# A change to a kernel

A Trainium2 kernel in raw Bass. Each change is traced through the code before it is run; then its result is given, and at the end why.

## The inputs

From the reference program:

~~~python
D_MODEL = 1024
BATCH = 1
SEQ = 256
DEPTH = 2
D_MIX = D_MODEL
HEAD_DIM = 64
A_HEADS = 6
A_DIM = A_HEADS * HEAD_DIM
IDX_HEADS = 4
IDX_DIM = 64
TOPK_MAX = 256
Q_BLOCK = 128
B_HEADS = 6
B_DK = 64
B_DV = 64
B_DIM = B_HEADS * B_DV
HGRN_CHUNK = 64
C_GROUPS = 4
C_DIM = D_MIX - A_DIM - B_DIM
C_GROUP_DIM = C_DIM // C_GROUPS
C_CHUNK = 128
ROPE_THETA = 10000.0
F_DENSE = 2816
N_EXPERTS = 8
TOP_K = 2
F_EXPERT = 3584
N_DENSE = (DEPTH + 1) // 2
N_MOE = DEPTH // 2
EPS = 1e-6
IN_WIDTHS = (A_DIM, HEAD_DIM, HEAD_DIM, IDX_HEADS * IDX_DIM, IDX_DIM, IDX_HEADS, B_HEADS * B_DK, B_HEADS * B_DK, B_HEADS * B_DV, B_HEADS * B_DV, 2 * C_DIM)
IN_DIM = sum(IN_WIDTHS)
N_HEADS = 16
HEAD_DIM_2 = D_MODEL // N_HEADS
HD = N_HEADS * HEAD_DIM_2
ROT_DIM = HEAD_DIM_2 // 4
ROPE_THETA_2 = 500000.0
N_KV_GROUPS = 2
HEADS_PER_GROUP = N_HEADS // N_KV_GROUPS
CMP_LEN = 32
CMP_STRIDE = 16
CMP_HIDDEN = 256
SLC_LEN = 64
SLC_TOPK = 16
WIN = 512
D_FF = 2816
CONV_W = 3
RMS_EPS = 1e-6
def setup_inputs(seed=0):
    out = dict(first_inputs(seed))
    for name, value in second_inputs(seed + 1).items():
        if name != "x":
            out[name + "_2"] = value
    return out
def setup_inputs(seed=0):
    import zlib
    import numpy as np
    out = dict(_drawn_inputs(seed))
    spreads = {}
    factors = {'hgrn_out_norm': 5.776,
     'gmlp_vnorm_g': 6.969,
     'gmlp_vnorm_b': 5.397,
     'gmlp_b_s': 8.0,
     'a_norm_2': 4.771,
     'a_b_f_2': 2.905,
     'a_q_gain_2': 8.0,
     'a_k_gain_2': 7.431,
     'kv_norm_2': 8.0,
     'kc_pe_2': 8.0,
     'vc_pe_2': 62.87,
     'kc_gain_2': 22.422,
     'ks_gain_2': 8.0,
     'kw_gain_2': 8.0,
     'b_norm_2': 8.0,
     'b_b_gate_2': 47.689,
     'b_q_gain_2': 8.0,
     'f_norm_2': 2.732,
     'f_conv_b_2': 5.722}
    for name, (base, spread) in spreads.items():
        noise = np.random.default_rng([zlib.crc32(name.encode()), seed]).standard_normal(out[name].shape)
        drawn = base * np.exp(spread * noise) if base else spread * noise
        out[name] = __import__('jax').numpy.asarray(drawn.astype(out[name].dtype))
    for name, factor in factors.items():
        out[name] = (out[name] * factor).astype(out[name].dtype)
    return out
~~~

## The kernel

This version passes the check below. Parts that the changes do not touch are left out, as marked.

~~~python
from contextlib import ExitStack, contextmanager
import numpy as np
import concourse.bass as bass
from concourse import mybir
F32 = mybir.dt.float32
F32R = mybir.dt.float32r
I32 = mybir.dt.int32
U32 = mybir.dt.uint32
ALU = mybir.AluOpType
ACT = mybir.ActivationFunctionType
AX = mybir.AxisListType
P = 128
D = 1024
KC = D // P
T = 256
TB = T // P
HD = 64
EPS = 1e-6
NEG = -1e30
GONE = -3e38
# ... lines 21 to 28 left out
HEADS2 = 16
FA_DIM = 3 * D + HEADS2
# ... lines 31 to 34 left out
FG = 512
# ... lines 36 to 40 left out
LEVELS = 7
# ... lines 42 to 49 left out
C_IOTA = C_INV2 + 8
C_E = C_IOTA + P
C_LM = C_E + (LEVELS + 2) * P
C_END = C_LM + LEVELS * P
# ... lines 54 to 87 left out
        for kind, nh, W, turn in parts:
# ... lines 89 to 105 left out
class Counts:
    def __init__(self, eng):
        self.eng, self.waited, self.signalled, self.turns = eng, {}, {}, []
# ... lines 109 to 113 left out
    def got(self, sem, k=1):
        self.waited[sem] = self.waited.get(sem, 0) + k
        return self._value(self.waited[sem], sem)
    def sent(self, sem, k=1):
        self.signalled[sem] = self.signalled.get(sem, 0) + k
        return self._value(self.signalled[sem], sem)
    @contextmanager
    def loop(self, n, rates):
        before = (dict(self.waited), dict(self.signalled))
# ... lines 123 to 131 left out
def build(nc, a, consts, out):
    with ExitStack() as ctx:
        def semaphore(name):
            return ctx.enter_context(nc.semaphore(name))
# ... lines 136 to 167 left out
        w_used = semaphore("w_used")
# ... lines 169 to 172 left out
        root_in = semaphore("root_in")
        root_out = semaphore("root_out")
# ... lines 175 to 179 left out
        att_trcopied = semaphore("att_trcopied")
# ... lines 181 to 195 left out
        lf_abs = semaphore("lf_abs")
        lf_exp = semaphore("lf_exp")
        lf_ln = semaphore("lf_ln")
# ... lines 199 to 222 left out
        lin_evac = semaphore("lin_evac")
# ... lines 224 to 233 left out
        heads_ready = semaphore("heads_ready")
# ... lines 235 to 243 left out
        spatial = semaphore("spatial")
        router_logits = semaphore("router_logits")
        router_rows = semaphore("router_rows")
# ... lines 247 to 252 stand in the diff
        kc_normed = semaphore("kc_normed")
        dve_step = semaphore("dve_step")
        stored = semaphore("stored")
# ... lines 256 to 272 left out
        with nc.sbuf_tensor("raw", [P, RAW, SLOT], F32) as raw:
# ... lines 274 to 278 left out
        with nc.sbuf_tensor("cond_wide", [P, KC, P], F32) as cond_wide, nc.sbuf_tensor("gate_sums", [P, D], F32) as gate_sums:
# ... lines 280 to 282 left out
        X = sb("X", [P, TB, D])
        Zf = sb("Z", [P, TB * FA_DIM])
        mix = sb("mix", [P, TB, D])
        const = sb("const", [P, C_END])
        small = sb("small", [P, 704])
        lp = sb("lp", [P, 576])
        arena = sb("arena", [P, 11520])
        ps = ctx.enter_context(nc.psum_tensor("ps", [P, 8, 512], F32))
        ident = const[:, C_ID:C_ID + P]
        ones = const[:, C_M01 + P:C_M01 + 2 * P]
        def zrows(width):
            return Zf[:, 0:TB * width].rearrange("p (b n) -> p b n", b=TB)
# ... lines 295 to 311 left out
        stat_a = sm(32)
        stat_b = sm(32)
# ... lines 314 to 337 left out
        fa_logf = sm(32, b=2)
        fa_c = sm(32, b=2)
# ... lines 340 to 356 left out
        ar.at = a1
        h_QK = ar(1536)
        h_W = ar(1536, i=2)
        ar.at = a1 + 6144
# ... lines 361 to 365 left out
        h_t3 = Cut(arena, 9472)(384, b=1)
        h_lb = Cut(arena, 10752)(768, b=2)
        h_O = Cut(arena, a1)(768, b=2)
        h_sq = Cut(arena, a1 + 768)(768, b=2)
        ar.at = a1 + 3072
# ... lines 371 to 374 left out
        ar.at = 0
# ... lines 376 to 379 left out
        b2 = ar.at
        attP2 = ar(1024)
        attT2 = ar(1024)
# ... lines 383 to 388 stand in the diff
        ar(1024)
        nqT = [ar(512), ar(512)]
        attP2c, attT2c = ar(1024), ar(1024)
        ar.at = b2
# ... lines 393 to 396 left out
        ar.at = b2
# ... lines 398 to 429 left out
        both = [("heads", 4, 66, None)] * 2
# ... lines 431 to 446 left out
        ar.at = a1
# ... lines 448 to 462 left out
        qg, kg = lp[:, 0:64], lp[:, 64:128]
        bf_b = lp[:, 128:144]
# ... lines 465 to 470 left out
        def linear_slots(w, n):
            got = []
            for f0 in range(0, n, FG):
                nf = min(FG, n - f0)
                nk = KC if nf <= FG // 2 else KC // 2
                got += [(nk, nf, rows(w, c, nk, f0, nf)) for c in range(0, KC, nk)]
            return got
        block = ctx.enter_context(nc.Block())
        def linears():
            s = {}
            for l in range(2):
                for half in range(2):
                    s[f"ada{l}{half}"] = linear_slots(a["w_ada"][l, :, half * 3 * D:(half + 1) * 3 * D], 3 * D)
                s[f"in{l}"] = linear_slots(a["w_in"][l], IN_DIM)
                s[f"out{l}"] = linear_slots(a["w_out"][l], D)
                s[f"own{l}"] = s[f"ada{l}0"][8:]
                s[f"ada{l}0"] = s[f"ada{l}0"][:8]
# ... lines 488 to 493 stand in the diff
                w = a[f"{n}c_w1_2"]
                s[f"{n}c"] = [(8, 256, rows(w, 0, 8, 0, 256)), (8, 256, rows(w, 8, 8, 0, 256))]
            s["nsa_in"] = linear_slots(a["b_w_in_2"][0], NSA_DIM)
            s["nsa_out"] = linear_slots(a["b_w_out_2"][0], D)
# ... lines 498 to 500 left out
        ORDER = ["ada00", "own0", "in0", "ada01", "out0", "gate0", "ffn0", "ada10", "own1", "in1", "ada11", "out1", "gate1", "over", "moe",
                 "fa_in", "fa_out", "conv0", "kv", "nsa_in", "kc", "vc", "nsa_out", "conv1"]
# ... lines 503 to 509 left out
        LEN, BASE = [], {}
# ... lines 511 to 525 left out
        def _(sp):
# ... lines 527 to 529 left out
            def load(src, nk, nf):
# ... lines 531 to 534 left out
                dst = raw[:, r, 0:nk * nf].rearrange("p (k f) -> p k f", k=nk)
                sp.dma_start(dst, src).then_inc(raw_full[r], 16)
# ... lines 537 to 591 left out
            sp.dma_start(out[0].rearrange("(b p) n -> p b n", p=P), X[:, :, :]).then_inc(stored, 16)
            sp.wait_ge(stored, 16)
        @block.gpsimd
        def _(pool):
            counts = Counts(pool)
            got, sent = counts.got, counts.sent
            def load(dst, src, sem, **how):
                pool.dma_start(dst, src, **how).then_inc(sem, 16)
# ... lines 600 to 665 left out
        def _(act):
# ... lines 667 to 681 left out
            def upto(k):
                while n[0] <= min(k, stop[0] - 1):
                    split()
            def linear(name):
                upto(BASE[name] + len(SL[name]) - 1 + HI - 1)
# ... lines 687 to 738 left out
            def square_sums(src):
                for b in range(TB):
                    act.wait_ge(x_ready, got(x_ready))
                    act.activation(H[:, b, :], src[:, b, :], ACT.Square, accum_out=sumsq[:, b:b + 1]).then_inc(sumsq_ready, 1)
            def root(x, times=1):
                for _ in range(times):
                    act.wait_ge(root_in, got(root_in))
                    act.activation(x, x, ACT.Sqrt).then_inc(root_out, 1)
# ... lines 747 to 750 left out
            def attend(at, bufs, Ts, places_of, heads=()):
                heads = iter(heads)
                def exps(i):
                    _, nh, W = at.parts[i]
                    s = at.nth[i]
                    act.wait_ge(att_centred, at.scored(i))
                    for h in range(nh):
                        x = bufs[s % 3][:, h * 256:h * 256 + W]
                        last = act.activation(x, x, ACT.Exp, bias=negmax[:, s % 4, h:h + 1],
                                              accum_out=rowsum[:, s % 4, h:h + 1])
                    last.then_inc(att_exp, 1)
                def copies(i):
                    kind, nh, W = at.parts[i]
                    s = at.nth[i]
                    found = ps[:, 6:8, :].rearrange("p k n -> p (k n)")
                    act.wait_ge(att_tr, at.all(i))
                    if kind == "heads":
                        dst, last_use = next(heads)
                        if last_use is not None:
                            act.wait_ge(att_scores, at.scored(last_use))
                        act.activation(dst[0:W, :], found[0:W, 0:nh * T], ACT.Copy).then_inc(att_trcopied, 1)
                        return
                    if s >= 2:
                        act.wait_ge(att_out, at.scored(i) - 2)
                    kw = min(W, P)
                    n_cols = nh * ((W + P - 1) // P) * P
                    act.activation(Ts[s % 2][0:kw, 0:n_cols], found[0:kw, 0:n_cols], ACT.Copy).then_inc(att_trcopied, 1)
                def out_high(i):
                    act.wait_ge(att_out, at.scored(i))
                    o = at.outs(i) - 1
                    hi, _ = places_of(i)
                    act.activation(hi, ps[:, 2 + o % 2, 0:at.parts[i][1] * HD].rearrange("p (k t) -> p k t", t=P),
                                   ACT.Copy).then_inc(att_high, 1)
                n = len(at.parts)
                for i in range(at.lead):
                    copies(i)
                for k in range(n + 5):
                    if 0 <= k - 1 < n and at.parts[k - 1][0] != "heads":
                        exps(k - 1)
                    if at.lead <= k - 3 < n:
                        copies(k - 3)
                    if k >= 5 and at.last[k - 5]:
                        out_high(k - 5)
            def copy_heads(dst, banks, rows_):
                act.wait_ge(heads_tr, got(heads_tr))
                for k, (bank, w) in enumerate(banks):
                    act.activation(dst[0:rows_, 512 * k:512 * k + w], ps[0:rows_, bank, 0:w], ACT.Copy).then_inc(heads_sb, 1)
# ... lines 798 to 831 left out
            def cond_columns():
                act.wait_ge(cond_ready, got(cond_ready))
                act.activation(xT_hi[:, 0:4, :].rearrange("p a (b m) -> p (a b) m", b=2),
                                         condT.unsqueeze(2).to_broadcast([P, KC, P]), ACT.Copy).then_inc(cond_hi, 1)
# ... lines 836 to 846 left out
            def whole_sums(l, groups):
                for g in groups:
                    act.wait_ge(w_used, whole_slot(l, 2 * g + 1) + 1)
                    dst = gate_sums[:, 512 * g - 2048:512 * g - 1536] if g >= 4 else arena[:, 512 * g:512 * g + 512]
                    act.activation(dst, ps[:, WHOLE_BANKS[g], :], ACT.Copy).then_inc(ada_sums, 1)
            def log_of_sigmoid(t):
                act.wait_ge(lf_abs, got(lf_abs))
                act.activation(t, t, ACT.Exp, scale=-1.0).then_inc(lf_exp, 1)
                act.wait_ge(lf_exp, sent(lf_exp))
                act.activation(t, t, ACT.Ln, bias=ones[:, 0:1]).then_inc(lf_ln, 1)
            for l in range(2):
# ... lines 858 to 877 left out
                act.activation(h_kk, z[:, :, BF:BF + BD], ACT.Sigmoid, scale=-1.0).then_inc(kk_ready, 1)
# ... lines 879 to 883 left out
                act.wait_ge(lin_evac, 10 + 12 * l)
# ... lines 885 to 890 left out
                for level in range(LEVELS + 1):
                    act.wait_ge(decay_sum, got(decay_sum))
                    if level >= 2:
                        act.wait_ge(level_prod, (LEVELS + 2) * l + level)
# ... lines 895 to 923 left out
                        act.wait_ge(w_hi_ready, split_by_now + MOE_SLOTS)
                    stop[0] = len(LEN)
                    experts(main_pass, BASE["moe"])
# ... lines 927 to 935 stand in the diff
            def conv_layer(name):
                act.wait_ge(conv_tr, got(conv_tr))
# ... lines 938 to 942 left out
            linear("kv")
            to_columns(bank=4)
            root(stat_a[:, 0:8])
# ... lines 946 to 957 left out
            act.activation(zn[:, :, D:NSA_DIM], zn[:, :, D:NSA_DIM], ACT.Sigmoid).then_inc(gates_sig, 1)
# ... lines 959 to 976 left out
        def _(pe):
# ... lines 978 to 990 left out
            def linear(name, blocks=TB, cond=False, between={}):
                f = gi = 0
                slots = SL[name]
                i = 0
                while i < len(slots):
                    nk, nf, _ = slots[i]
                    per = KC // nk
                    if gi >= 2:
                        pe.wait_ge(lin_evac, got(lin_evac))
                    for part in range(per):
                        hi, lo = slot(nk)
                        for k in range(nk):
                            c = part * nk + k
                            for b in range(blocks):
                                if cond:
                                    xh, xl = (x[:, c // 2, c % 2 * P:c % 2 * P + P] for x in (xT_hi, xT_lo))
                                else:
                                    xh, xl = (x[:, c, b * P:(b + 1) * P] for x in (xT_hi, xT_lo))
                                last = three(ps[:, 2 * (gi % 2) + b, 0:nf], xh, xl, hi[:, k, :], lo[:, k, :],
                                             c == 0, c == KC - 1)
                        last.then_inc(w_used, 1)
                    if gi in between:
                        between[gi]()
                    i += per
                    gi += 1
                got(lin_evac, min(2, gi))
# ... lines 1017 to 1033 left out
            def turns(n_, bank):
                for _ in range(n_):
                    pe.matmul(ps[:, bank, :], ident, const[:, 0:FG], start=True, stop=True)
            def to_columns(src, first=0, bank=0, blocks=True, beside=None):
                for b in range(TB):
                    if b == 0 or blocks:
                        pe.wait_ge(rows_ready, got(rows_ready))
                    for k in range(first // 2, 4):
                        for c in range(max(first, 2 * k), 2 * k + 2):
                            last = pe.transpose(ps[:, bank + k, (c % 2) * T + b * P:(c % 2) * T + (b + 1) * P],
                                                src[:, b, c * P:(c + 1) * P], ident)
                        if b == TB - 1:
                            last.then_inc(tr_psum, 1)
                if beside:
                    beside()
                pe.wait_ge(xT_ready, got(xT_ready, 4 - first // 2))
            def attend(at, bufs, Ts, ops):
                def transposed(i):
                    kind, nh, W = at.parts[i]
                    if i:
                        pe.wait_ge(att_trcopied, at.all(i - 1))
                    if kind == "heads":
                        rows_of = ops[i]
                        for h in range(nh):
# ... lines 1058 to 1065 left out
                    for c in range(nch):
                        for h in range(nh):
                            u = (c * 2 + h % 2) * (nh // 2) + h // 2
# ... lines 1069 to 1072 left out
                def scores(i):
                    q, k, _, heads = ops[i]
                    _, nh, W = at.parts[i]
# ... lines 1076 to 1084 left out
                def sums(i):
                    v = ops[i][2]
                    _, nh, W = at.parts[i]
# ... lines 1088 to 1094 left out
                    n_v, shared = nh // 2, len(v) == 1
                    for parity in range(2):
                        out_ = ps[HD * parity:HD * parity + HD, 2 + o % 2, :]
                        for j in range(1 if shared else n_v):
                            w = n_v * P if shared else P
                            for c in range(nch):
                                x = ((c * 2 + parity) * n_v + j) * P
                                last = pe.matmul(out_[:, j * P:j * P + w], v[0 if shared else 2 * j + parity](c),
                                                 Ts[s % 2][0:kw, x:x + w], start=at.first[i] and c == 0,
                                                 stop=at.last[i] and c == nch - 1)
                    last.then_inc(att_out, 1)
                n = len(at.parts)
                for i in range(at.lead):
                    transposed(i)
                for k in range(n + 4):
                    if at.lead <= k - 3 < n:
                        transposed(k - 3)
                    if k < n and at.parts[k][0] != "heads":
                        scores(k)
                    if 0 <= k - 4 < n and at.parts[k - 4][0] != "heads":
# ... lines 1115 to 1225 left out
            for l in range(2):
# ... lines 1227 to 1232 left out
                def head_columns():
                    pe.wait_ge(heads_ready, got(heads_ready))
# ... lines 1235 to 1239 left out
                linear(f"in{l}", between={0: lambda: pe.wait_ge(own_gate_taken, 2 * l + 2), 4: head_columns})
                pe.wait_ge(heads_sb, got(heads_sb, 4))
                for b in range(TB):
                    W = (b + 1) * P
# ... lines 1244 to 1248 left out
                pe.wait_ge(lin_evac, got(lin_evac, 0))
# ... lines 1250 to 1273 left out
                def products(level):
                    W = h_W[:, level % 2, :]
# ... lines 1276 to 1332 left out
                else:
# ... lines 1334 to 1344 left out
                    turns(3, 6)
                    tri = const[:, C_E + (LEVELS + 1) * P:C_E + (LEVELS + 2) * P]
                    pe.wait_ge(chosen_places, got(chosen_places))
                    pe.matmul(ps[:, 5, 0:8], tri, chosen[:, 0, :], start=True, stop=True)
                    pe.matmul(ps[:, 5, 8:16], ones, chosen[:, 0, :], start=True, stop=False)
                    pe.matmul(ps[:, 5, 8:16], tri, chosen[:, 1, :], start=False, stop=True)
                    pe.matmul(ps[:, 5, 16:24], ones, chosen[:, 0, :], start=True, stop=False)
                    pe.matmul(ps[:, 5, 16:24], ones, chosen[:, 1, :], start=False, stop=True).then_inc(places, 1)
                    turns(6, 6)
# ... lines 1354 to 1358 left out
                        pe.wait_ge(w_used, ROUTED)
                        pe.sem_inc(w_used, MOE_SLOTS)
                        pe.wait_ge(w_used, ROUTED + MOE_SLOTS)
# ... lines 1362 to 1375 stand in the diff
            def fa_blocks(hb, copied):
                qT, kT = qTb[hb % 2], kTb[hb % 2]
                return [(lambda h, b=b: qT[0:66, h * T + b * P:h * T + (b + 1) * P],
                         lambda h, b=b: kT[0:66, h * T:h * T + (b + 1) * P],
                         [lambda c, h=h: z[:, c, 2 * D + (4 * hb + h) * HD:2 * D + (4 * hb + h + 1) * HD]
                          for h in range(4)], copied)
                        for b in range(TB)]
            attend(fa, fa_bufs, fa_T, fa_rows(0) + fa_rows(1) + fa_blocks(0, 1) + fa_rows(2) + fa_blocks(1, 3) +
                   fa_rows(3) + fa_blocks(2, 7) + fa_blocks(3, 11))
            linear("fa_out")
            def conv_layer(l):
                pe.wait_ge(ld_conv, 32 * (l + 1))
                for j in range(4):
                    last = pe.transpose(ps[:, 7, j * 44:(j + 1) * 44], conv_rows[0:44, j, :], ident[0:44, 0:44])
                last.then_inc(conv_tr, 1)
                pe.wait_ge(conv_sb, got(conv_sb))
                turns(4, 5)
# ... lines 1393 to 1395 left out
            turns(5, 2)
            to_columns(H)
            linear("kv")
# ... lines 1399 to 1408 left out
            def key_columns():
                pe.wait_ge(heads_ready, got(heads_ready))
# ... lines 1411 to 1435 left out
            pe.wait_ge(lin_evac, got(lin_evac, 0))
# ... lines 1437 to 1450 left out
            pe.wait_ge(heads_ready, got(heads_ready))
# ... lines 1452 to 1470 left out
        def _(dve):
# ... lines 1472 to 1475 left out
            def split():
# ... lines 1477 to 1481 left out
                dve.tensor_tensor(w_lo[:, k % RAW, 0:LEN[k]], raw[:, k % RAW, 0:LEN[k]],
                                  w_hi[:, k % HI, 0:LEN[k]].bitcast(F32), ALU.subtract).then_inc(w_lo_ready, 1)
                n[0] += 1
            def upto(k):
                while n[0] <= min(k, stop[0] - 1):
                    split()
            def step(ins):
                ins.then_inc(dve_step, 1)
                dve.wait_ge(dve_step, sent(dve_step))
            def tt(o, x, y, op):
                step(dve.tensor_tensor(o, x, y, op))
            def ts(o, x, s1, op0, s2=None, op1=None):
                if op1 is None:
                    step(dve.tensor_scalar(o, x, s1, None, op0))
                else:
                    step(dve.tensor_scalar(o, x, s1, s2, op0, op1))
# ... lines 1498 to 1505 stand in the diff
                    upto(BASE[name] + i + per - 1 + (ahead if i + per == len(slots) else 2))
                    dve.wait_ge(w_used, BASE[name] + i + per)
# ... lines 1508 to 1514 stand in the diff
                for k in range(first // 2, 4):
                    c = max(first, 2 * k)
                    dve.wait_ge(xT_hi_ready, got(xT_hi_ready))
                    dve.tensor_tensor(xT_lo[:, c:2 * k + 2, :],
                                      ps[:, bank + k, :].rearrange("p (k t) -> p k t", k=2)[:, c - 2 * k:2, :],
                                      xT_hi[:, c:2 * k + 2, :].bitcast(F32), ALU.subtract).then_inc(xT_ready, 1)
            def inv_root(o, x, width, overlapped=None):
                ts(o, x, 1.0 / width, ALU.mult, EPS, ALU.add)
                dve.reciprocal(o, o).then_inc(root_in, 1)
                dve.wait_ge(root_in, sent(root_in))
                if overlapped:
                    overlapped()
                dve.wait_ge(root_out, got(root_out))
            gains = [0]
            def inv_rms():
                dve.wait_ge(sumsq_ready, got(sumsq_ready, 2))
                inv_root(rstd, sumsq, D)
# ... lines 1532 to 1537 left out
            def norm_rows(adaptive):
                scale = mod[:, 1, :] if adaptive else gain
# ... lines 1540 to 1551 left out
            def gain_taken():
                beat().then_inc(gain_free, 1)
                dve.wait_ge(gain_free, sent(gain_free))
            def into_rows(z):
                def evac(gi, bank, f, nf):
                    step(dve.tensor_copy(z[:, 0, f:f + nf], ps[:, bank, 0:nf]))
                    dve.tensor_copy(z[:, 1, f:f + nf], ps[:, bank + 1, 0:nf]).then_inc(lin_evac, 1)
                    dve.wait_ge(lin_evac, sent(lin_evac))
                return evac
            def into_residual(gate):
                def evac(gi, bank, f, nf):
# ... lines 1563 to 1573 left out
                    beat().then_inc(lin_evac, 1)
                    dve.wait_ge(lin_evac, sent(lin_evac))
                return evac
            mods = [0]
            def condition():
                beat().then_inc(cond_ready, 1)
# ... lines 1580 to 1583 left out
                dve.tensor_tensor(xT_lo[:, 0:4, :].rearrange("p a (b m) -> p (a b) m", b=2), cb, xT_hi[:, 0:4, :].rearrange("p a (b m) -> p (a b) m", b=2).bitcast(F32), ALU.subtract).then_inc(cond_cols, 1)
                dve.wait_ge(cond_cols, sent(cond_cols))
            def ada(name):
                flat = arena[:, 0:3 * D]
                bias = flat if name == "ada00" else bias_late
                def evac(gi, bank, f, nf):
# ... lines 1590 to 1592 left out
                    dve.tensor_tensor(flat[:, f:f + nf], bias[:, f:f + nf], ps[:, bank, 0:nf], ALU.add).then_inc(lin_evac, 1)
                    dve.wait_ge(lin_evac, sent(lin_evac))
                def rows_in_memory():
                    dve.wait_ge(ld_x, 16)
                    beat().then_inc(x_ready, 2)
# ... lines 1598 to 1601 left out
                between = {2: inv_rms, 3: rows_of_norm}
# ... lines 1603 to 1614 left out
            def first_angles():
# ... lines 1616 to 1620 left out
                beat().then_inc(angles_ready, 1)
                dve.wait_ge(angles_ready, sent(angles_ready))
            def second_angles():
# ... lines 1624 to 1630 left out
                beat().then_inc(angles_ready, 1)
                dve.wait_ge(angles_ready, sent(angles_ready))
            def beat():
                return dve.tensor_copy(tick[:, 1:2], tick[:, 0:1])
# ... lines 1635 to 1657 left out
            def attend(at, bufs, places_of, ops):
                def maxima(i):
                    _, nh, W = at.parts[i]
                    mask = ops[i][0]
                    s = at.nth[i]
                    dve.wait_ge(att_scores, at.scored(i))
                    if s >= 3:
                        dve.wait_ge(att_tr, at.all(at.scored_part(s - 3)))
                    for h in range(nh):
                        dve.tensor_tensor_reduce(
                            out=bufs[s % 3][:, h * 256:h * 256 + W],
                            in0=ps[:, 4 * (1 - s % 2) + h % 2, (h // 2) * 256:(h // 2) * 256 + W], in1=mask,
                            scale=HD ** -0.5, scalar=GONE, op0=ALU.add, op1=ALU.max,
                            accum_out=rowmax[:, s % 4, h:h + 1]).then_inc(dve_step, 1)
                    dve.wait_ge(dve_step, sent(dve_step, nh))
                    dve.tensor_scalar(negmax[:, s % 4, 0:nh], rowmax[:, s % 4, 0:nh], -1.0, None,
                                      ALU.mult).then_inc(att_centred, 1)
                def scaled(i):
                    kind, nh, W = at.parts[i]
                    _, weight, kept = ops[i]
                    s = at.nth[i]
                    total, inverse = rowsum[:, s % 4, 0:nh], rinv[:, s % 4, 0:nh]
                    dve.wait_ge(att_exp, at.scored(i))
                    x = bufs[s % 3][:, 0:nh * 256].rearrange("p (h w) -> p h w", h=nh)[:, :, 0:W]
                    if kind == "few":
                        tt(x, x, kept.unsqueeze(1).to_broadcast([P, nh, W]), ALU.mult)
                        step(dve.tensor_reduce(total, x, AX.X, ALU.add))
                        ts(total, total, 1.0, ALU.max)
                    step(dve.reciprocal(inverse, total))
                    if weight is not None:
                        tt(inverse, inverse, weight, ALU.mult)
                    dve.tensor_tensor(x, x, inverse.unsqueeze(2).to_broadcast([P, nh, W]), ALU.mult).then_inc(att_scaled, 1)
                def out_low(i):
                    o = at.outs(i) - 1
                    hi, lo = places_of(i)
                    dve.wait_ge(att_high, at.outs(i))
                    dve.tensor_tensor(lo, ps[:, 2 + o % 2, 0:at.parts[i][1] * HD].rearrange("p (k t) -> p k t", t=P),
                                      hi.bitcast(F32), ALU.subtract).then_inc(att_taken, 1)
                n = len(at.parts)
                for k in range(n + 5):
                    if k < n and at.parts[k][0] != "heads":
                        maxima(k)
                    if 0 <= k - 1 < n and at.parts[k - 1][0] != "heads":
# ... lines 1701 to 1711 stand in the diff
                return dve.scalar_tensor_tensor(dst[:, 2:T], u[:, 0:T - 2], w[0], dst[:, 2:T], ALU.mult, ALU.add)
            def dense(name, conv):
                for g in range(N_GROUPS):
# ... lines 1715 to 1719 left out
                    if conv:
                        for m, dst in ((0, cgate), (1, cval)):
                            dve.wait_ge(w_used, k + m + 1)
                            for j in range(2):
                                c = m * 22 + 2 * g + j
                                w = [convT[:, t * 44 + c:t * 44 + c + 1] for t in range(4)]
                                last = taps(dst[:, h + j * T:h + (j + 1) * T],
# ... lines 1727 to 1742 left out
                    dve.tensor_tensor(aT_lo[:, h // T:h // T + 2, :], act_f[:, cols].rearrange("p (j t) -> p j t", j=2),
                                      aT_hi[:, h // T:h // T + 2, :].bitcast(F32), ALU.subtract).then_inc(act_ready, 1)
# ... lines 1745 to 1749 left out
            def experts(to, base):
# ... lines 1751 to 1755 left out
                def act_low():
                    dve.wait_ge(to.act_hi, got(to.act_hi))
                    dve.tensor_tensor(aT_lo[:, :, 0:P], ps[:, 2, :].rearrange("p (j t) -> p j t", j=NT),
                                      aT_hi[:, :, 0:P].bitcast(F32), ALU.subtract).then_inc(to.act_cols, 1)
# ... lines 1760 to 1762 left out
                def signal_picked():
                    beat().then_inc(to.picked, 1)
                    dve.wait_ge(to.picked, sent(to.picked))
                def gathered_low(e):
                    x0 = e % 2 * P
                    for k in range(2):
                        dve.wait_ge(to.xg_hi_ready, got(to.xg_hi_ready))
                        dve.tensor_tensor(xT_lo[:, 4 * k:4 * k + 4, x0:x0 + P],
                                          ps[:, 6 + k, :].rearrange("p (c t) -> p c t", c=4),
                                          xT_hi[:, 4 * k:4 * k + 4, x0:x0 + P].bitcast(F32),
                                          ALU.subtract).then_inc(to.xg_ready, 1)
# ... lines 1774 to 1811 left out
            def add_gated(of):
                for b in range(TB):
                    tt(acc[:, b, :].rearrange("p (k n) -> p k n", k=2), of(b),
# ... lines 1815 to 1828 stand in the diff
            lp_loads = 0
            for l in range(2):
                if l == 0:
                    condition()
                ada(f"ada{l}0")
                if l:
                    beat().then_inc(lb_free, 1)
                    dve.wait_ge(lb_free, sent(lb_free))
                z = zrows(IN_DIM)
                F = z[:, :, BF:BF + BD]
                def roped(b):
                    for c0, nh in ((AQ, 7), (IQ, 5)):
                        rope(z[:, b, c0:c0 + nh * HD].rearrange("p (h d) -> p h d", h=nh), nh, 32,
                             cos1[:, b, :], sin1[:, b, :], rope_t)
                def roped_first():
# ... lines 1844 to 1846 left out
                    if l:
# ... lines 1848 to 1851 left out
                        beat().then_inc(lb_diff, 1)
                        dve.wait_ge(lb_diff, sent(lb_diff))
                def heads_made():
# ... lines 1855 to 1857 left out
                    dve.tensor_scalar(iw_half, z[:, :, IW:IW + IDX_HEADS], IDX_HEADS ** -0.5, None, ALU.mult).then_inc(heads_ready, 1)
                    dve.wait_ge(heads_ready, sent(heads_ready))
# ... lines 1860 to 1863 left out
                def forget_begun():
                    if l:
                        dve.wait_ge(lb_ln, got(lb_ln))
                        tt(h_lb[:, 0, :], lb_rows[:, 1, :], h_t1[:, 0, :], ALU.subtract)
                        tt(h_lb[:, 1, :], lb_rows[:, 0, :], h_t1[:, 0, :], ALU.subtract)
                    dve.scalar_tensor_tensor(h_t1, F, -1.0, F, ALU.mult, ALU.max).then_inc(lf_abs, 1)
                    dve.wait_ge(lf_abs, sent(lf_abs))
                def forget_made():
                    dve.wait_ge(lf_ln, got(lf_ln))
                    stt(h_LF, F, 0.0, h_t1, ALU.min, ALU.subtract)
                    if l:
                        lb = h_lb[:, 0:1, :].to_broadcast([P, TB, BD])
                        lcomp = h_lb[:, 1:2, :].to_broadcast([P, TB, BD])
                        tt(h_LF, h_LF, lcomp, ALU.add)
                        tt(h_t2, h_LF, lb, ALU.subtract)
                        tt(h_LF, h_LF, lb, ALU.max)
                        dve.scalar_tensor_tensor(h_t1, h_t2, -1.0, h_t2, ALU.mult, ALU.max).then_inc(lf_abs, 1)
                        dve.wait_ge(lf_abs, sent(lf_abs))
# ... lines 1882 to 1886 left out
                if l:
                    dve.wait_ge(lf_ln, got(lf_ln))
# ... lines 1889 to 1891 left out
                beat().then_inc(rec_rows, 1)
                dve.wait_ge(rec_rows, sent(rec_rows))
                for b in range(TB):
                    W = (b + 1) * P
# ... lines 1896 to 1902 left out
                    if b == 0:
                        beat().then_inc(idx_taken, 1)
# ... lines 1905 to 1931 left out
                def place_level(level):
# ... lines 1933 to 1941 left out
                    for a_ in range(2):
                        dst = halves(h_A[:, 768 * a_:768 * a_ + 768], level)[1].rearrange("p (u n) m -> p u n m", u=6)
# ... lines 1944 to 1951 left out
                beat().then_inc(ws_free, 1)
# ... lines 1953 to 1966 left out
                dve.tensor_tensor(V, V, vn_b.unsqueeze(1).to_broadcast([P, TB, C_DIM]), ALU.add).then_inc(v_normed, 1)
                dve.wait_ge(v_normed, sent(v_normed))
                dve.wait_ge(ld_ws, 32 * (l + 1))
                dve.tensor_tensor(ws, ws, const[:, C_M01:C_M01 + P].unsqueeze(1).to_broadcast([P, 4, P]), ALU.mult).then_inc(ws_masked, 1)
# ... lines 1971 to 1974 left out
                beat().then_inc(bias_free, 1)
# ... lines 1976 to 1989 left out
                dve.tensor_tensor(mix[:, :, 2 * BD:D], g_t, z[:, :, CU:CU + C_DIM], ALU.mult).then_inc(rows_ready, 1)
                dve.wait_ge(rows_ready, sent(rows_ready))
                beat().then_inc(lp_free, 1)
                dve.wait_ge(lp_free, sent(lp_free))
                beat().then_inc(gain_free, 1)
# ... lines 1995 to 2013 left out
                dve.tensor_tensor(mod[:, 2, :], gate_sums[:, :], bias_late[:, 2 * D:3 * D], ALU.add).then_inc(bias_taken, 1)
# ... lines 2015 to 2017 left out
                else:
# ... lines 2019 to 2028 left out
                    dve.tensor_tensor(ew[:, :, 0], best[:, :, 1], best[:, :, 0], ALU.subtract).then_inc(gate_diff, 1)
# ... lines 2030 to 2036 left out
                    beat().then_inc(chosen_places, 1)
# ... lines 2038 to 2071 left out
            for b in range(TB):
                dve.scalar_tensor_tensor(X[:, b, :], X[:, b, :], rstd[:, b:b + 1], gain, ALU.mult,
                                         ALU.mult).then_inc(x_ready, 1)
                dve.wait_ge(x_ready, sent(x_ready))
            beat().then_inc(gain_free, 1)
            dve.wait_ge(gain_free, sent(gain_free))
# ... lines 2078 to 2108 stand in the diff
            attend(fa, fa_bufs, fa_places, rows_ + rows_ + fa_blocks(0) + rows_ + fa_blocks(1) + rows_ + fa_blocks(2) + fa_blocks(3))
            beat().then_inc(conv_free, 1)
            dve.wait_ge(conv_free, sent(conv_free))
            beat().then_inc(gain_free, 1)
            dve.wait_ge(gain_free, sent(gain_free))
            linear("fa_out", into_residual(False))
            def conv_layer(name):
# ... lines 2116 to 2119 left out
                for b in range(TB):
                    x = X[:, b, :].rearrange("p (k n) -> p k n", k=2)
# ... lines 2122 to 2124 left out
            beat().then_inc(cmp_free, 1)
# ... lines 2126 to 2150 left out
            beat().then_inc(dup_ready, 1)
# ... lines 2152 to 2160 left out
            for i, (x, g) in enumerate(zip(keys, (ksg, kwg))):
                scale = stat_a[:, 4 * i:4 * i + 4].rearrange("p (b h) -> p b h", b=TB)
# ... lines 2163 to 2167 left out
            beat().then_inc(heads_ready, 1)
            dve.wait_ge(heads_ready, sent(heads_ready))
            def blocks():
                dve.wait_ge(raw_sb, got(raw_sb, 4))
                for i in range(2):
                    for side in range(2):
                        part = slice(side * HD, (side + 1) * HD)
                        src = rawT[i][part, :].rearrange("p (g n l s) -> p s l g n", g=2, l=8, s=2)[:, side]
# ... lines 2176 to 2179 left out
                    beat().then_inc(blk_ready, 1)
                    dve.wait_ge(blk_ready, sent(blk_ready))
                for i in range(2):
                    dve.wait_ge(blk_hi, got(blk_hi))
                    dve.tensor_tensor(blk_hl[i][1], blk32[i].rearrange("p l n -> p (l n)"),
                                      blk_hl[i][0].bitcast(F32), ALU.subtract).then_inc(blk_lo, 1)
            linear("nsa_in", into_rows(zn), between={0: blocks})
            z = zn
            dve.tensor_tensor(z[:, :, D:NSA_DIM], z[:, :, D:NSA_DIM], bgate.unsqueeze(1).to_broadcast([P, TB, 3 * HEADS2]), ALU.add).then_inc(bgate_added, 1)
# ... lines 2189 to 2193 left out
            for b in range(TB):
                scale = stat_a[:, HEADS2 * b:HEADS2 * b + HEADS2]
# ... lines 2196 to 2213 left out
            beat().then_inc(kc_normed, 1)
            dve.wait_ge(kc_normed, sent(kc_normed))
            beat().then_inc(heads_ready, 1)
            dve.wait_ge(heads_ready, sent(heads_ready))
# ... lines 2218 to 2230 left out
            beat().then_inc(conv_free, 1)
            dve.wait_ge(conv_free, sent(conv_free))
            beat().then_inc(gain_free, 1)
# ... lines 2234 to 2236 left out
            beat().then_inc(result, 1)
# ... lines 2238 to 2259 left out
~~~

## The check

Each version is built for the chip and then run in the instruction-level simulator with its race detector on. The run must end, and the outputs must be finite and agree with the reference within bounds. A version can fail by a data race, a semaphore race, a deadlock, NaN or inf, wrong values, a read of memory that it has not written, or a refusal by the build. The simulator fills memory that was never written with NaN and refuses most reads of bytes that still belong to an earlier tile.

## Change 1, to the kernel above

~~~diff
--- before.py
+++ after.py
@@ -247,6 +247,7 @@
         router_sb = semaphore("router_sb")
         fa_logf_ready = semaphore("fa_logf_ready")
         fa_cumsum = semaphore("fa_cumsum")
+        head_squares = semaphore("head_squares")
         dup_ready = semaphore("dup_ready")
         blk_lo = semaphore("blk_lo")
         cmp_out = semaphore("cmp_out")
@@ -383,6 +384,7 @@
         qa, ka = ar(TB * HEADS2 * 66, b=2), ar(TB * HEADS2 * 66, b=2)
         attP2b, attT2b = ar(1024), ar(1024)
         fa_sq = ar(1024)
+        head_sq = arena[:, b2:b2 + 2048].rearrange("p (b n) -> p b n", b=2)
         qTb, kTb = ([Zf[:, b * FA_DIM + 1024 * i:b * FA_DIM + 1024 * (i + 1)] for i in range(2)] for b in range(2))
         ar.at = b2 + 2048
         attP2d = ar(1024)
@@ -488,6 +490,7 @@
                 s[f"gate{l}"] = s[f"ada{l}1"][10:]
                 s[f"ada{l}1"] = s[f"ada{l}1"][:10]
             s["fa_in"] = linear_slots(a["a_w_in_2"][0], FA_DIM)
+            s["fa_in"] = s["fa_in"][-1:] + s["fa_in"][:-1]
             s["fa_out"] = linear_slots(a["a_w_out_2"][0], D)
             s["kv"] = linear_slots(a["kv_w_2"], KV_DIM)
             for n in "kv":
@@ -927,9 +930,16 @@
             square_sums(X)
             root(rstd)
             norm()
+            upto(BASE["fa_in"] + 4)
+            log_of_sigmoid(stat_b)
+            for i in range(2):
+                upto(BASE["fa_in"] + 8 + 4 * i)
+                act.wait_ge(lin_evac, 24 + 3 + 2 * i)
+                x = zrows(FA_DIM)[:, :, i * D:(i + 1) * D]
+                act.activation(head_sq, x, ACT.Square).then_inc(head_squares, 1)
+                upto(BASE["fa_in"] + 10 + 2 * i)
+                root(stat_a)
             linear("fa_in")
-            log_of_sigmoid(stat_b)
-            root(stat_a[:, 0:16], 4)
             attend(fa, fa_bufs, fa_T, fa_places, [(qTb[0], None), (kTb[0], None), (qTb[1], None), (kTb[1], None), (qTb[0], 5), (kTb[0], 5),
                                        (qTb[1], 9), (kTb[1], 9)])
             linear("fa_out")
@@ -1362,14 +1372,14 @@
                     experts(main_pass)
             turns(18, 5)
             to_columns(H)
-            linear("fa_in")
             z = zrows(FA_DIM)
-            pe.wait_ge(fa_logf_ready, got(fa_logf_ready))
-            tri = const[:, C_E + (LEVELS + 1) * P:C_E + (LEVELS + 2) * P]
-            pe.matmul(ps[:, 0, 0:16], tri, fa_logf[:, 0, :], start=True, stop=True)
-            pe.matmul(ps[:, 0, 16:32], ones, fa_logf[:, 0, :], start=True, stop=False)
-            pe.matmul(ps[:, 0, 16:32], tri, fa_logf[:, 1, :], start=False, stop=True).then_inc(fa_cumsum, 1)
-            turns(24, 6)
+            def forget_sums():
+                pe.wait_ge(fa_logf_ready, got(fa_logf_ready))
+                tri = const[:, C_E + (LEVELS + 1) * P:C_E + (LEVELS + 2) * P]
+                pe.matmul(ps[:, 4, 0:16], tri, fa_logf[:, 0, :], start=True, stop=True)
+                pe.matmul(ps[:, 4, 16:32], ones, fa_logf[:, 0, :], start=True, stop=False)
+                pe.matmul(ps[:, 4, 16:32], tri, fa_logf[:, 1, :], start=False, stop=True).then_inc(fa_cumsum, 1)
+            linear("fa_in", between={2: forget_sums})
             pe.wait_ge(heads_ready, got(heads_ready))
             def fa_rows(hb):
                 return [lambda h, b, src=src: src[:, b, (4 * hb + h) * 66:(4 * hb + h + 1) * 66] for src in (qa, ka)]
@@ -1498,8 +1508,9 @@
             def stt(o, x, s, y, op0, op1):
                 step(dve.scalar_tensor_tensor(o, x, s, y, op0, op1))
             def linear(name, evac, between={}, ahead=2):
-                f = gi = i = 0
+                gi = i = 0
                 slots = SL[name]
+                f = 3 * D if name == "fa_in" else 0
                 while i < len(slots):
                     nk, nf, _ = slots[i]
                     per = KC // nk
@@ -1508,7 +1519,7 @@
                     evac(gi, 2 * (gi % 2), f, nf)
                     if gi in between:
                         between[gi]()
-                    f += nf
+                    f = (f + nf) % FA_DIM if name == "fa_in" else f + nf
                     i += per
                     gi += 1
             def to_columns(first=0, bank=0):
@@ -1701,11 +1712,6 @@
                         scaled(k - 1)
                     if k >= 5 and at.last[k - 5]:
                         out_low(k - 5)
-            def log_sigmoid(o, x, t, second=None):
-                dve.scalar_tensor_tensor(t, x, -1.0, x, ALU.mult, ALU.max).then_inc(lf_abs, 1)
-                dve.wait_ge(lf_abs, sent(lf_abs))
-                dve.wait_ge(lf_ln, got(lf_ln))
-                stt(o, x, 0.0, t, ALU.min, ALU.subtract)
             def taps(dst, u, w):
                 ts(dst, u, w[2], ALU.mult, w[3], ALU.add)
                 stt(dst[:, 1:T], u[:, 0:T - 1], w[1], dst[:, 1:T], ALU.mult, ALU.add)
@@ -1815,14 +1821,6 @@
                        mod[:, 2, :].rearrange("p (k n) -> p k n", k=2), ALU.mult)
                     dve.tensor_tensor(X[:, b, :], X[:, b, :], acc[:, b, :], ALU.add).then_inc(x_ready, 1)
                     dve.wait_ge(x_ready, sent(x_ready))
-            def head_norm(dst, src, nh, g, rows_=P, sq=None):
-                x = src
-                t = sq[0:rows_, 0:nh * HD].rearrange("p (h d) -> p h d", h=nh)
-                tt(t, x, x, ALU.mult)
-                step(dve.tensor_reduce(stat_a[0:rows_, 0:nh], t, AX.X, ALU.add))
-                inv_root(stat_a[0:rows_, 0:nh], stat_a[0:rows_, 0:nh], HD)
-                tt(dst, x, stat_a[0:rows_, 0:nh].unsqueeze(2).to_broadcast([rows_, nh, HD]), ALU.mult)
-                tt(dst, dst, g[0:rows_, :].unsqueeze(1).to_broadcast([rows_, nh, HD]), ALU.mult)
             step(dve.memset(tick, 0.0))
             dve.wait_ge(cond_tr, got(cond_tr))
             step(dve.tensor_copy(condT, ps[:, 7, 0:KC]))
@@ -2078,31 +2076,50 @@
             lp_loads += 128
             dve.wait_ge(ld_lp, lp_loads)
             norm()
-            linear("fa_in", into_rows(zrows(FA_DIM)))
             z = zrows(FA_DIM)
-            tt(fa_logf, z[:, :, 3 * D:FA_DIM], bf_b.unsqueeze(1).to_broadcast([P, TB, HEADS2]), ALU.add)
             lf_t = stat_b.rearrange("p (b h) -> p b h", b=2)
-            log_sigmoid(fa_logf, fa_logf, lf_t)
-            beat().then_inc(fa_logf_ready, 1)
-            dve.wait_ge(fa_logf_ready, sent(fa_logf_ready))
-            for src0, dst, g in ((0, qa, qg), (D, ka, kg)):
+            def forget_begun():
+                tt(fa_logf, z[:, :, 3 * D:FA_DIM], bf_b.unsqueeze(1).to_broadcast([P, TB, HEADS2]), ALU.add)
+                dve.scalar_tensor_tensor(lf_t, fa_logf, -1.0, fa_logf, ALU.mult, ALU.max).then_inc(lf_abs, 1)
+                dve.wait_ge(lf_abs, sent(lf_abs))
+            def forget_made():
+                dve.wait_ge(lf_ln, got(lf_ln))
+                dve.scalar_tensor_tensor(fa_logf, fa_logf, 0.0, lf_t, ALU.min, ALU.subtract).then_inc(fa_logf_ready, 1)
+                dve.wait_ge(fa_logf_ready, sent(fa_logf_ready))
+            def forget_columns():
+                dve.wait_ge(fa_cumsum, got(fa_cumsum))
+                step(dve.tensor_copy(fa_c.rearrange("p b h -> p (b h)"), ps[:, 4, 0:32]))
+                up8 = float(HD) ** 0.5
+                for b in range(TB):
+                    q4 = qa[:, b, :].rearrange("p (h d) -> p h d", h=HEADS2)
+                    k4 = ka[:, b, :].rearrange("p (h d) -> p h d", h=HEADS2)
+                    c = fa_c[:, b, :].unsqueeze(2)
+                    step(dve.memset(q4[:, :, 64:65], up8))
+                    ts(q4[:, :, 65:66], c, up8, ALU.mult)
+                    ts(k4[:, :, 64:65], c, -1.0, ALU.mult)
+                    step(dve.memset(k4[:, :, 65:66], 1.0))
+            def head_sums():
+                dve.wait_ge(head_squares, got(head_squares))
+                step(dve.tensor_reduce(stat_a, head_sq.rearrange("p b (h d) -> p (b h) d", d=HD), AX.X, ALU.add))
+                ts(stat_a, stat_a, 1.0 / HD, ALU.mult, EPS, ALU.add)
+                dve.reciprocal(stat_a, stat_a).then_inc(root_in, 1)
+                dve.wait_ge(root_in, sent(root_in))
+            def heads_normed(src0, dst, g):
+                dve.wait_ge(root_out, got(root_out))
                 for b in range(TB):
                     x = z[:, b, src0:src0 + D].rearrange("p (h d) -> p h d", h=HEADS2)
                     o = dst[:, b, :].rearrange("p (h d) -> p h d", h=HEADS2)[:, :, 0:HD]
-                    head_norm(o, x, HEADS2, g, sq=fa_sq)
-            dve.wait_ge(fa_cumsum, got(fa_cumsum))
-            step(dve.tensor_copy(fa_c.rearrange("p b h -> p (b h)"), ps[:, 0, 0:32]))
-            up8 = float(HD) ** 0.5
-            for b in range(TB):
-                q4 = qa[:, b, :].rearrange("p (h d) -> p h d", h=HEADS2)
-                k4 = ka[:, b, :].rearrange("p (h d) -> p h d", h=HEADS2)
-                c = fa_c[:, b, :].unsqueeze(2)
-                step(dve.memset(q4[:, :, 64:65], up8))
-                ts(q4[:, :, 65:66], c, up8, ALU.mult)
-                ts(k4[:, :, 64:65], c, -1.0, ALU.mult)
-                step(dve.memset(k4[:, :, 65:66], 1.0))
-            beat().then_inc(heads_ready, 1)
-            dve.wait_ge(heads_ready, sent(heads_ready))
+                    scale = stat_a[:, HEADS2 * b:HEADS2 * (b + 1)]
+                    tt(o, x, scale.unsqueeze(2).to_broadcast([P, HEADS2, HD]), ALU.mult)
+                    tt(o, o, g.unsqueeze(1).to_broadcast([P, HEADS2, HD]), ALU.mult)
+            def keys_made():
+                head_sums()
+                heads_normed(D, ka, kg)
+                beat().then_inc(heads_ready, 1)
+                dve.wait_ge(heads_ready, sent(heads_ready))
+            linear("fa_in", into_rows(zrows(FA_DIM)),
+                   {0: forget_begun, 1: forget_made, 2: forget_columns, 3: head_sums,
+                    4: lambda: heads_normed(0, qa, qg), 5: keys_made})
             def fa_blocks(hb):
                 return [(const[:, C_NEG + AT[b]:C_NEG + AT[b] + (b + 1) * P], None, None) for b in range(TB)]
             rows_ = [None] * 2
~~~

### Trace

1. The diff, in order.
 - Semaphore `head_squares` is new.
 - `head_sq` is a view of `arena[b2:b2+2048]`, which covers `attP2` and `attT2`.
 - `s["fa_in"]` is rotated so its last slot comes first.
 - ACT gets splits, the log-sigmoid, two Squares into `head_sq` and two `root(stat_a)`, all before `linear("fa_in")`.
 - PE moves the forget sums into `between` at group 2, from bank 0 to bank 4. `turns(24, 6)` goes.
 - DVE `linear` starts `f` at 3*D and wraps at `FA_DIM`.
 - `log_sigmoid` and `head_norm` go.
 - DVE spreads the gate, query and key work over groups 0 to 5 of `fa_in`. `heads_ready` now comes at group 5.

2. Shapes. `FA_DIM` is 3*1024+16 = 3088. `linear_slots` gives six 512-wide groups of two slots (nk 4) and one 16-wide group of one slot (nk 8), so 13 slots. After rotation, gi 0 is the gate (slot 0), gi 1,2 are q (slots 1-4), gi 3,4 are k (5-8), and gi 5,6 are v (9-12). DVE `f` runs 3072, (3072+16)%3088 = 0, 512, 1024, 1536, 2048, 2560. Every group lands in its own columns.

3. Does ACT's absolute `act.wait_ge(lin_evac, 24 + 3 + 2 * i)` fit? `ada{l}0` keeps 8 slots = 4 groups. `IN_DIM` is 2884 = 6 groups, and `out` is 2 groups: 12 per layer. That agrees with `10 + 12 * l` in the unchanged code (4+6), and gives 24 after two layers. The expert code's increments are partly left out; nothing printed adds to `lin_evac` there. 27 then means gi 0-2 are evacuated (q complete) and 29 means gi 3,4 are (k complete). `evac` steps block 0 before signalling with block 1, so both blocks are in memory.

4. Can the new interleaving deadlock? DVE at gi 0 needs splits to BASE+2, at gi 1 to BASE+4. ACT does `upto(BASE["fa_in"] + 4)` before `log_of_sigmoid`, and DVE signals `lf_abs` after gi 0. At gi 2 DVE needs BASE+6 and at gi 3 BASE+8; ACT's `8 + 4*0` covers both before the Square. At gi 4 it needs BASE+10, which ACT does before `root`. At gi 5 it needs BASE+12, done before the second Square. PE's `forget_sums` after gi 2 waits for `fa_logf_ready`, sent after gi 1, which PE has already issued. PE's gi 3 waits for gi 1's evacuation. No cycle appears in these lines; ACT's own split waits are left out.

5. Is `head_sq` overwritten while it is read? The first reduce precedes `root_in`; ACT's `root` waits on it before the second Square. After `ar.at` passes b2+2048, `qa` begins, so `head_sq` does not overlap `qa` or `ka`. DVE's `maxima` writes `attP2` only after `head_sums`, whose reduce is stepped.

6. `stat_a` is `sm(32)`. The reduce output is 2*16 = 32 values, and the root covers all 32. `heads_normed` for q ends in stepped `tt` calls before `keys_made` rewrites it. Two `root_in` meet two ACT roots and two `root_out` waits. This balances.

7. `qa` and `ka` are now written while PE still reads `xT_hi`/`xT_lo`. Their definitions are left out, so their separation cannot be confirmed from an address.

8. Bank 4: `forget_sums` writes it after gi 2; the linear itself uses banks 0 to 3 only. The second `start=True` clears the bank's bits, but the first sum is already complete, so the numbers hold. The Trainium skill's PSUM page says `first_mm` clears bits and not data. DVE copies bank 4 in `forget_columns`, before `heads_ready`, and PE's first scores in banks 4,5 come after that wait.

9. Now the wait that moved. Formerly `heads_ready` was signalled after the whole DVE `linear("fa_in", ...)`, hence after every evacuation. Now `keys_made` signals it at gi 5, and gi 6 is evacuated afterwards. What does gi 6 hold? `evac(gi, 2 * (gi % 2), f, nf)` with gi = 6 reads banks 0 and 1; PE wrote `ps[:, 2 * (gi % 2) + b]`, banks 0 and 1.

10. What does PE do after gi 6? Its `linear` ends with `got(lin_evac, min(2, gi))`, which only counts and emits no wait. Its last wait inside, at gi 6, was for gi 4. Next come `pe.wait_ge(heads_ready, ...)`, which covers gi 5 and not gi 6, and then `attend`. The unchanged code elsewhere has `pe.wait_ge(lin_evac, got(lin_evac, 0))` after a linear; none stands between `fa_in` and this `attend`.

11. Run `attend` on PE. The ops are rows(0), rows(1), blocks(0): parts 0-3 are "heads", parts 4 and 5 are scored with s = 0 and s = 1. DVE reads scores from `ps[:, 4 * (1 - s % 2) + h % 2, ...]`: banks 4,5 for s = 0 and banks 0,1 for s = 1. PE transposes the lead parts, at k = 4 issues `scores(4)`, at k = 5 `scores(5)`, which writes banks 0,1. The first `att_scaled`-dependent transpose, `transposed(4)`, comes only at k = 7.

12. Does anything order `scores(5)` after DVE's gi 6 copies? The body of `scores` is partly left out. Waits for a reused score buffer would concern s-2, which does not exist for s = 1. `att_trcopied` comes from ACT, whose heads copies wait on `att_tr` and optionally `att_scores`, neither from DVE. ACT's preceding `root` waits on `root_in`, sent inside gi 5's `keys_made`, before gi 6. `w_used` comes from PE itself. No printed line carries gi 6's `lin_evac` to PE.

13. How close is it in time? After `heads_ready`, DVE still runs `upto(BASE + 12 + 2)`, up to two splits of a 4*512 slot, then two 512-wide copies, each stepped. PE meanwhile does sixteen head transposes, gated by ACT's four copies. Either may come first. If PE wins, it overwrites v columns 2560-3071 before they are copied, and hits the same bank as a DVE read, a hardware error by the Trainium skill's PSUM page.

14. The v rows in `z` are a milder case. PE's `sums` follow ACT's exps, which follow `att_centred`, issued by DVE after its linear. That chain orders the SBUF read; it begins too late for `scores(5)`.

15. Remaining: whether a left-out line still calls `head_norm` or `log_sigmoid` cannot be seen. The finding of steps 9 to 12 is missing ordering on PSUM banks 0 and 1, independent of values. A race detector should report it; a lucky schedule would otherwise give right numbers. The forecast is a data race between PE's scores for s = 1 and DVE's evacuation of the last v group.

Verdict before the run: it fails with a data race (chance of passing: 12 in 100).

### Result

The version failed with a data race.

~~~text
PsumBankConflict: PSUM bank conflict (core 0): PE WRITE(ps) and the earlier DVE READ(ps) both use PSUM bank 0, partitions 0-31, and nothing orders them: the earlier instruction is DVE instruction #1274 and engine PE is only synchronized with DVE instructions through #1271.
Prior Instruction I-27587 : DVE TensorCopy wait:S[w_used]>=798 out=[dt.float32@Z_set+2560:[[6176, 128], [1, 512]]] in=[dt.float32@ps_set:[[4096, 128], [1, 512]]]  update:S[dve_step]++1
Current Instruction I-19725 :  PE Matmult wait:S[att_trcopied]>=10 out=[dt.float32@ps_set:[[4096, 128], [1, 256]]] in=[dt.float32@Z_set+3088:[[6176, 66], [1, 256]], dt.float32@Z_set+128:[[6176, 66], [1, 128]]] start_tensor_calc=True stop_tensor_calc=True tile_size=(128, 128) tile_position=(0, 0) 
~~~

## Trying a fix

Steps 9 to 12 found it: DVE #1274 is gi 6's bank-0 copy into `Z_set+2560`; PE's write is `scores(5)`, with `Z_set+128` and `Z_set+3088` as query and key. `heads_ready` moved ahead of that copy, so PE needs the final `lin_evac` count before `attend`.

~~~diff
--- before.py
+++ after.py
@@ -1382,4 +1382,5 @@
             linear("fa_in", between={2: forget_sums})
             pe.wait_ge(heads_ready, got(heads_ready))
+            pe.wait_ge(lin_evac, got(lin_evac, 0))
             def fa_rows(hb):
                 return [lambda h, b, src=src: src[:, b, (4 * hb + h) * 66:(4 * hb + h + 1) * 66] for src in (qa, ka)]
~~~

PE's `linear` already counts all seven evacuations, so `got(lin_evac, 0)` names the last without shifting later counts. DVE sends it after both copies of gi 6, which closes banks 0 and 1 and also orders the last v columns before `sums`. That evacuation needs only splits and matmuls issued before the wait, so no cycle appears. The remaining risk is a later fault behind the first: wrong values, or an arena overlap through left-out addresses. Chance of passing: 86 in 100.

The patched version passed the check.

The run confirms that with PE's final `lin_evac` wait no race or later fault shows; the patched version was not run on a chip. It cures the fault with more order than needed: the count is needed only before `scores(5)`, not before all of `attend`, yet the lead transposes and `scores(4)`, which use other banks, also wait for gi 6. A wait in `attend` just before `scores(5)` would leave both unordered with gi 6; it was not run.

## Why change 1 failed

A signal sent inside an evacuation loop covers the groups evacuated before it and no later one. Before the change, `heads_ready` followed the whole DVE `linear("fa_in", ...)`, so the one wait on it also protected banks 0 and 1 for `attend`.

The Trainium skill's PSUM page makes a TensorE write overlapping a VectorE read of one bank and quadrant a hardware error, so on a chip the failing version could end with that error and wrong values.

The trace in hindsight. The forecast was right, and steps 9 to 12 decided it.

Step 13 is wrong in "sixteen head transposes": each heads part fills `nh * T` = 1024 columns at 128 per transpose, so 8 per part and 24 over parts 0 to 2, the ones that PE issues before `scores(5)`. Its "four copies" is wrong too: with `if i:` and `at.all(i - 1)`, the transposes of those parts wait for two of ACT's copies.

Step 5 rested on the unprinted `fa_bufs`, steps 11 and 12 partly on the cut bodies of `transposed` and `scores` and on the unprinted `at.lead`, and steps 7 and 15 on left-out lines. The message settles step 12: nothing orders the two accesses. The patched version keeps the moves in the code and passes, so the doubts of steps 7 and 15 close for the simulator.

To carry over. When a semaphore signalled after a whole evacuation loop is moved inside it, list what the later groups still read and write, their PSUM banks and the rows they fill, and check that every later conflicting access by another engine is ordered after their evacuation by some other path.
